# A change to a kernel

A Trainium2 kernel in raw Bass. Each change is traced through the code before it is run; then its result is given, and at the end why.

## The inputs

From the reference program:

~~~python
D_MODEL = 1024
BATCH = 1
SEQ = 512
DEPTH = 2
N_MIXERS = 2
N_CONV_LAYERS = (DEPTH + N_MIXERS - 1) // N_MIXERS
N_ATTN_LAYERS = DEPTH // N_MIXERS
NORM_EPS = 1e-6
CONV_WIDTH = 3
HEAD_DIM = 64
HEADS_PER_GROUP = D_MODEL // HEAD_DIM
DILATED_GROUPS = ((128, 1), (512, 4), (2048, 16))
N_ATTN_GROUPS = len(DILATED_GROUPS)
QKV_WIDTH = N_ATTN_GROUPS * 3 * HEADS_PER_GROUP * HEAD_DIM
ROPE_THETA = 10000.0
N_EXPERT_GROUPS = 4
EXPERTS_PER_GROUP = 4
N_EXPERTS = N_EXPERT_GROUPS * EXPERTS_PER_GROUP
FINE_TOP_K = 2
EXPERT_FF = D_MODEL // 2
kernel_name = "hybrid_shortconv_dilated_attn_hmoe"
_drawn_inputs = setup_inputs
def setup_inputs(seed: int = 0) -> dict:
    key = jax.random.key(seed)
    ks = jax.random.split(key, 20)
    f32 = jnp.float32
    nrm = lambda k, shape, s: jax.random.normal(k, shape, f32) * s
    d_s = D_MODEL ** -0.5
    return {
        "x": nrm(ks[0], (BATCH, SEQ, D_MODEL), 1.0),
        "positions": jnp.broadcast_to(jnp.arange(SEQ, dtype=jnp.int32), (BATCH, SEQ)),
        "norm_mix": 1.0 + nrm(ks[1], (DEPTH, D_MODEL), 0.05),
        "norm_ffn": 1.0 + nrm(ks[2], (DEPTH, D_MODEL), 0.05),
        "norm_final": 1.0 + nrm(ks[3], (D_MODEL,), 0.05),
        "conv_w_in": nrm(ks[4], (N_CONV_LAYERS, D_MODEL, 3 * D_MODEL), d_s),
        "conv_w": nrm(ks[5], (N_CONV_LAYERS, CONV_WIDTH, D_MODEL), CONV_WIDTH ** -0.5),
        "conv_w_out": nrm(ks[6], (N_CONV_LAYERS, D_MODEL, D_MODEL), d_s),
        "attn_w_qkv": nrm(ks[7], (N_ATTN_LAYERS, D_MODEL, QKV_WIDTH), d_s),
        "attn_w_o": nrm(ks[8], (N_ATTN_LAYERS, D_MODEL, D_MODEL), d_s),
        "w_coarse": nrm(ks[9], (DEPTH, D_MODEL, N_EXPERT_GROUPS), d_s),
        "b_coarse": nrm(ks[10], (DEPTH, N_EXPERT_GROUPS), 0.01),
        "w_fine": nrm(ks[11], (DEPTH, N_EXPERT_GROUPS, D_MODEL, EXPERTS_PER_GROUP), d_s),
        "b_fine": nrm(ks[12], (DEPTH, N_EXPERT_GROUPS, EXPERTS_PER_GROUP), 0.01),
        "w_gate": nrm(ks[13], (DEPTH, N_EXPERTS, D_MODEL, EXPERT_FF), d_s),
        "w_up": nrm(ks[14], (DEPTH, N_EXPERTS, D_MODEL, EXPERT_FF), d_s),
        "w_down": nrm(ks[15], (DEPTH, N_EXPERTS, EXPERT_FF, D_MODEL), EXPERT_FF ** -0.5),
    }
def setup_inputs(seed=0):
    import zlib
    import numpy as np
    out = dict(_drawn_inputs(seed))
    spreads = {}
    factors = {'b_coarse': 6.709, 'b_fine': 3.953}
    for name, (base, spread) in spreads.items():
        noise = np.random.default_rng([zlib.crc32(name.encode()), seed]).standard_normal(out[name].shape)
        drawn = base * np.exp(spread * noise) if base else spread * noise
        out[name] = __import__('jax').numpy.asarray(drawn.astype(out[name].dtype))
    for name, factor in factors.items():
        out[name] = (out[name] * factor).astype(out[name].dtype)
    return out
~~~

## The kernel

This version passes the check below. Parts that the changes do not touch are left out, as marked.

~~~python
from contextlib import ExitStack
import numpy as np
import concourse.bass as bass
from concourse import mybir
ALU = mybir.AluOpType
ACT = mybir.ActivationFunctionType
AX = mybir.AxisListType
F = mybir.dt.float32
FR = mybir.dt.float32r
BF = mybir.dt.bfloat16
I32 = mybir.dt.int32
P = 128
D = 1024
S = 512
NT = S // P
KD = D // P
FF = 512
KF = FF // P
NG, NPG = 4, 4
NE = NG * NPG
HD = 64
NATT = 3
KB = 1024
EPS = 1e-6
NEG = -1e30
CAND = NE * NT
MAX_ITEMS = NE + 2 * S // P
MIN_ITEMS = NE
ITEM_COLS = 32
KEYS = S + 2 * P
# ... lines 31 to 35 left out
def build(nc, x, positions, norm_mix, norm_ffn, norm_final, conv_w_in, conv_w, conv_w_out, attn_w_qkv,
# ... lines 37 to 52 left out
    with ExitStack() as ctx:
        base = -(-nc.sbuf_base // 64) * 64
        def at(name, shape, dt, off):
            return nc.alloc_sbuf_tensor_at(name, shape, dt, offset=base + int(off))
        A, B = 0, 16 * KB
        C = B + 32 * KB
        DR = C + 32 * KB
        E = DR + 24 * KB
        FG = E + int(72.25 * KB)
# ... lines 62 to 65 left out
        xT_hi_all = at("xT_hi_all", [P, KD, S], FR, B)
        xT_lo_all = at("xT_lo_all", [P, KD, S], FR, B + 16 * KB)
# ... lines 68 to 85 left out
        hn = [at(f"hn{i}", [P, D], F, FG + 4 * KB * i) for i in range(2)]
        gain = at("gain", [P, D], F, FG + 8 * KB)
# ... lines 88 to 97 left out
        def temp(name, shape, dt=F):
            n = 4 * int(np.prod(shape[1:]))
            t = at(name, shape, dt, rt_off[0])
            rt_off[0] += -(-n // 32) * 32
            assert rt_off[0] <= E + int(56.25 * KB)
            return t
        g_off = [G]
        def keep(name, shape, dt=F):
            n = (2 if dt == BF else 4) * int(np.prod(shape[1:]))
            t = at(name, shape, dt, g_off[0])
# ... lines 108 to 125 stand in the diff
        rstd = keep("rstd", [P, NT])
        neghalf = keep("neghalf", [P, 1])
# ... lines 128 to 130 left out
        gates = keep("gates", [P, 2, NT])
# ... lines 132 to 134 left out
        dest_col = keep("dest_col", [P, 1], I32)
        items = keep("items", [1, ITEM_COLS + 2], I32)
# ... lines 137 to 143 stand in the diff
        def start_temp(name, shape, dt=F):
            t = at(name, shape, dt, s_off[0])
            s_off[0] += -(-4 * int(np.prod(shape[1:])) // 32) * 32
            return t
# ... lines 148 to 155 left out
        row_i = start_temp("row_i", [P, 1], I32)
        row_m = start_temp("row_m", [P, 1], I32)
# ... lines 158 to 190 stand in the diff
        ps = ctx.enter_context(nc.psum_tensor("ps", [P, 8, 512], F))
        def sem(name):
            return ctx.enter_context(nc.semaphore(name))
        gain_in = sem("gain_in")
        x_in = [sem(f"x_in{r}") for r in range(NT)]
        sp_passed, pool_passed, dve_passed = sem("sp_passed"), sem("pool_passed"), sem("dve_passed")
        pos_in, conv_in = sem("pos_in"), sem("conv_in")
        router_in = sem("router_in")
# ... lines 199 to 204 left out
        ssq_ready, rstd_ready, hn_ready, h_ready = sem("ssq_ready"), sem("rstd_ready"), sem("hn_ready"), sem("h_ready")
        x_turned, x_hi, x_lo = sem("x_turned"), sem("x_hi"), sem("x_lo")
# ... lines 207 to 211 left out
        hn_stored = [sem(f"hn_stored{i}") for i in range(2)]
        out_stored = [sem(f"out_stored{i}") for i in range(2)]
        rope_in, rope_added, qk_turned, qkT_ready, v_ready = (
            sem("rope_in"), sem("rope_added"), sem("qk_turned"), sem("qkT_ready"), sem("v_ready"))
        pads_cleared = sem("pads_cleared")
        q_padded, inverted, scaled = sem("q_padded"), sem("inverted"), sem("scaled")
        scored, masked, expd, p_turned, pt_a, pt_b, pv_done, o_stored = (
# ... lines 219 to 224 stand in the diff
            sem("pos_done"), sem("onehots"), sem("list_step"), sem("valid_ready"),
            sem("rank_done"), sem("item_oh_ready"), sem("items_done"))
        routed = sem("routed")
        M = []
        for l in range(2):
            M.append({k: sem(f"m{l}_{k}") for k in (
# ... lines 231 to 255 left out
        def _(sp):
# ... lines 257 to 276 left out
            def later_weights(l):
                with sp.Fori(0, NE - 2) as i:
                    gate_up(l, i + 1, 4, i)
# ... lines 280 to 286 stand in the diff
                    down(l, expert(i), 8, i)
                down(l, expert(later), 4, later)
            def y_back(l):
                later = later_items(sp)
                sp.wait_ge(M[l]["ystored"], later * 16 + 16)
                sp.sem_inc(sp_passed, 1)
# ... lines 293 to 296 left out
            def qkv_unit(j, rev, chunk):
                col = (chunk % NATT) * (3 * D) + (chunk // NATT) * 512 + (j % 6 // 2) * D
                dense(U_QKV + j, rev, w_qkv_v[:, 4 * (j % 2):4 * (j % 2) + 4, bass.ds(col, 512)])
# ... lines 300 to 309 stand in the diff
            for r in range(NT):
                sp.dma_start(h[:, r, :], x_v[:, r, :]).then_inc(x_in[r], 16)
                if r == 0:
# ... lines 313 to 323 stand in the diff
                dense(U_OUT + j, 0, w_out_v[:, 4 * (j % 2):4 * (j % 2) + 4, 512 * (j // 2):512 * (j // 2) + 512])
            def store_rows(first):
                for r in range(NT):
                    sp.wait_ge(hn_ready, first + r + 1)
                    sp.dma_start(hn_dram[r * P:(r + 1) * P, :], hn[r % 2][:, :]).then_inc(hn_stored[r % 2], 16)
            sp.wait_ge(mix_lo, 8)
# ... lines 330 to 364 left out
        def _(pool):
            steps = [0]
            def after(ins):
                steps[0] += 1
                ins.then_inc(pool_step, 1)
                pool.wait_ge(pool_step, steps[0])
            def rstd_tile(first, r):
                pool.wait_ge(ssq_ready, first + r + 1)
                after(pool.tensor_scalar(msq[:, r:r + 1], ssq[:, r:r + 1], 1.0 / D, EPS, ALU.mult, ALU.add))
                pool.tensor_tensor(rstd[:, r:r + 1], msq[:, r:r + 1], neghalf[:, :], ALU.pow).then_inc(rstd_ready, 1)
            def rstd_tiles(first):
                for r in range(NT):
                    rstd_tile(first, r)
# ... lines 378 to 394 stand in the diff
            pool.iota(dest_id[:, :, :], pattern=[[S, 2], [P, NT]], base=-2 * S, channel_multiplier=1, allow_small_or_imprecise_dtypes=True)
            pool.iota(cand_c[:, :], pattern=[[0, 1]], base=0, channel_multiplier=1, allow_small_or_imprecise_dtypes=True)
            pool.iota(row_i[:, :], pattern=[[0, 1]], base=0, channel_multiplier=1)
            pool.iota(dil0[:, :, :], pattern=[[0, 32], [1, 4]], base=0, channel_multiplier=0,
                      allow_small_or_imprecise_dtypes=True).then_inc(consts_ready, 1)
            rstd_tiles(0)
            after(pool.memset(mask[:, :, :], 0.0))
            for r in range(NT):
# ... lines 403 to 405 left out
                after(pool.affine_select(out=win, in_=win, compare_op=ALU.is_ge, fill=NEG, base=P - r,
                                         pattern=[[1, NT], [4, P]], channel_multiplier=-4))
                last = pool.affine_select(out=mask[:, r, S:S + P], in_=mask[:, r, S:S + P], compare_op=ALU.is_ge,
                                          fill=NEG, base=0, pattern=[[-1, P]], channel_multiplier=1)
            pool.wait_ge(rows_ready, 1)
            for r in range(NT):
                last = pool.affine_select(out=mask[:, r, S + P:KEYS], in_=dil[:, :, :].rearrange("p b q -> p (b q)"),
                                          compare_op=ALU.is_ge, fill=NEG, base=0, pattern=[[-1, P]],
                                          channel_multiplier=1)
# ... lines 415 to 421 stand in the diff
                for stored in hn_stored:
# ... lines 423 to 456 left out
            def rope_sum(g4):
                for r in range(NT):
                    pool.wait_ge(rope_in, g4 + r + 1)
# ... lines 460 to 466 stand in the diff
                with pool.Fori(0, NATT) as g:
# ... lines 468 to 471 left out
                pool.wait_ge(qkT_ready, s * 24 + 24 + 4)
# ... lines 473 to 479 stand in the diff
        def _(act):
            def hi(uc, rev=0):
                act.wait_ge(raw_in[uc % RAW], rev * 32 + (uc // RAW + 1) * 16)
                act.wait_ge(unit_done, rev * 6 + uc + 1)
                act.activation(W_hi[uc % SPLIT][:, :, :], raw[uc % RAW][:, :, :], ACT.Copy).then_inc(split_hi, 1)
            def square(r, first, ready, count):
                act.wait_ge(ready, count)
                if first + r:
                    act.wait_ge(ssq_ready, first + r)
                act.activation(square_out[:, :], h[:, r, :], ACT.Square,
                               accum_out=ssq[:, r:r + 1]).then_inc(ssq_ready, 1)
            def turn_hi(stage, r):
                act.wait_ge(x_turned, 4 * min(stage, 3) + r + 1)
                act.activation(xT_hi_all[:, :, r * P:(r + 1) * P],
                               ps[:, 2 * r:2 * r + 2, :].rearrange("p a (k n) -> p (a k) n", n=P), ACT.Copy
                               ).then_inc(x_hi, 1)
            def squares_and_turn(stage, first, ready):
                for r in range(NT):
                    if r == NT - 1:
                        turn_hi(stage, 0)
                    square(r, first, *ready(r))
                for r in range(1, NT):
# ... lines 502 to 507 stand in the diff
                act.wait_ge(s["done"], rev * 6 + c + 1)
                act.activation(MW_hi[c % MSPLIT][:, :, :], m_raw[c % MRAW][:, :, :], ACT.Copy).then_inc(s["hi"], 1)
# ... lines 510 to 569 left out
            with act.Fori(0, 2) as c:
                for q in range(3):
                    hi(2 * q + 2, c)
                    for b in range(4):
                        if q == 0:
                            wait_in_block(act, c, 0, b)
                            act.activation(c_gate[:, b, :], ps[:, b, :], ACT.Copy).then_inc(c_ready, 1)
                        if q == 2:
                            act.wait_ge(gated, c * 4 + b + 1 + 4)
                            act.activation(mixT_hi[:, bass.ds(c * 4 + b, 1), :].rearrange("p a n -> p (a n)"),
                                           conv_o[:, b, :], ACT.Copy).then_inc(mix_hi, 1)
# ... lines 581 to 587 stand in the diff
            hi(U_QKV + 1)
            squares_and_turn(2, 8, lambda r: (h_ready, 4 + r + 1))
            def softmax_exp(w, s32):
                act.wait_ge(masked, s32 + w + 1 + 2)
                act.activation(prob[w % 2][:, :], prob[w % 2][:, :], ACT.Exp, bias=neg_max[:, w:w + 1],
                               scale=-1.0, accum_out=denom[:, w:w + 1]).then_inc(expd, 1)
# ... lines 594 to 636 left out
            for j in range(4):
                act.activation(xT_hi_all[:, 2 * j:2 * j + 2, :].rearrange("p a n -> p (a n)"), out_blocks(j), ACT.Copy
# ... lines 639 to 645 stand in the diff
                square(r, 16, h_ready, 12 + r + 1)
        @block.vector
        def _(dve):
            steps = [0]
            def after(ins):
                steps[0] += 1
                ins.then_inc(dve_step, 1)
                dve.wait_ge(dve_step, steps[0])
# ... lines 654 to 686 left out
            def turn_lo(stage, r):
                dve.wait_ge(x_hi, 4 * stage + r + 1)
                sl = slice(r * P, (r + 1) * P)
                dve.tensor_tensor(xT_lo_all[:, :, sl],
                                  ps[:, 2 * r:2 * r + 2, :].rearrange("p a (k n) -> p (a k) n", n=P),
                                  xT_hi_all[:, :, sl].bitcast(F), ALU.subtract).then_inc(x_lo, 1)
            def norm_and_turn(k, first, stage, made):
                for r in range(made, NT):
                    norm_row(k, first, r)
                    if r == NT - 1 and stage == 0:
                        lo(0)
                    if r >= 1:
# ... lines 699 to 799 stand in the diff
                dve.tensor_tensor(MW_lo[c % MSPLIT][:, :, :], m_raw[c % MRAW][:, :, :],
                                  MW_hi[c % MSPLIT][:, :, :].bitcast(F), ALU.subtract).then_inc(s["lo"], 1)
# ... lines 802 to 885 left out
            after(dve.tensor_scalar(row_m[:, :], row_i[:, :], 3, None, ALU.bitwise_and))
# ... lines 887 to 900 stand in the diff
                def link(ins, k):
                    ins.then_inc(dve_step, 1)
                    dve.wait_ge(dve_step, c * (4 * conv_chain) + (base_step + k + 1))
                for q in range(3):
# ... lines 905 to 929 left out
                    if q == 2:
                        for b in range(4):
# ... lines 932 to 934 left out
                            dve.tensor_tensor(dst, conv_o[:, b, :], src, ALU.subtract).then_inc(mix_lo, 1)
                    lo(2 * q + 3, c)
# ... lines 937 to 948 stand in the diff
            combine(0, 2, 8)
            router_split(1)
# ... lines 951 to 997 left out
            for j in range(4):
                dve.wait_ge(x_hi, 12 + j + 1)
                dve.tensor_tensor(xT_lo_all[:, 2 * j:2 * j + 2, :].rearrange("p a n -> p (a n)"), out_blocks(j),
                                  xT_hi_all[:, 2 * j:2 * j + 2, :].rearrange("p a n -> p (a n)").bitcast(F),
                                  ALU.subtract).then_inc(x_lo, 1)
            lo(54)
# ... lines 1004 to 1014 stand in the diff
        def _(pe):
            def turn_rows(first):
                for r in range(NT):
                    pe.wait_ge(hn_ready, first + r + 1)
                    for k in range(KD):
                        rows = hn[r % 2][:, k * P:(k + 1) * P]
                        ins = pe.transpose(ps[:, 2 * r + k // 4, (k % 4) * P:(k % 4 + 1) * P], rows, ident[:, :])
                    ins.then_inc(x_turned, 1)
            def project(u0, xh, xl, split, halves):
                for c in range(2):
                    for kh in range(2):
# ... lines 1026 to 1029 left out
                        for r in range(NT):
# ... lines 1031 to 1033 left out
                                              W_lo[u % 2][:, k, :], kh == 0 and k == 0, kh == 1 and k == 3)
                            if kh == 1 and r < NT - 1:
# ... lines 1036 to 1076 stand in the diff
                xl = xT_lo_all[:, 0:2, :].rearrange("p a (k n) -> p (a k) n", n=P)
                ah, al = (t[:, 2, :].rearrange("p (k n) -> p k n", n=P) for t in (xT_hi_all, xT_lo_all))
# ... lines 1079 to 1142 left out
            with pe.Fori(0, 2) as c:
                for q in range(3):
                    for kh in range(2):
                        uc = 2 * q + kh
                        pe.wait_ge(split_lo, c * 6 + RAW + uc + 1)
                        for b in range(4):
# ... lines 1149 to 1154 left out
                                              kh == 0 and k == 0, kh == 1 and k == 3)
                            if kh == 1 and b < 3:
# ... lines 1157 to 1163 stand in the diff
            pe.sem_inc(v_ready, 4)
            pe.sem_inc(rope_added, 2)
# ... lines 1166 to 1172 left out
            with pe.Fori(0, 2) as s:
# ... lines 1174 to 1231 left out
                for w in range(32):
# ... lines 1233 to 1239 left out
                    for n in range(6):
                        ins = pe.transpose(ps[:, 4 + n // 4, (n % 4) * P:(n % 4 + 1) * P],
                                           prob[w % 2][:, n * P:(n + 1) * P], ident[:, :])
# ... lines 1243 to 1249 stand in the diff
        "attn_w_o", "w_coarse", "b_coarse", "w_fine", "b_fine", "w_gate", "w_up", "w_down"]
def kernel(**inputs):
# ... lines 1252 to 1263 left out
~~~

## The check

Each version is built for the chip and then run in the instruction-level simulator with its race detector on. The run must end, and the outputs must be finite and agree with the reference within bounds. A version can fail by a data race, a semaphore race, a deadlock, NaN or inf, wrong values, a read of memory that it has not written, or a refusal by the build. The simulator fills memory that was never written with NaN and refuses most reads of bytes that still belong to an earlier tile.

## Change 1, to the kernel above

~~~diff
--- before.py
+++ after.py
@@ -108,18 +108,23 @@
             g_off[0] += -(-n // 32) * 32
             return t
         ident = keep("ident", [P, P])
-        below = keep("below", [P, P])
-        ones = keep("ones", [P, P])
+        ones_r = keep("ones_r", [P, P], FR)
+        ones = ones_r[:, :].bitcast(F)
         iota_f = keep("iota_f", [P, P])
         mask = keep("mask", [P, NT, KEYS], BF)
         cos_t = keep("cos_t", [P, NT, HD])
         sin_t = keep("sin_t", [P, NT, HD])
-        conv_rows = keep("conv_rows", [24, P])
         conv_c = keep("conv_c", [P, 24])
         wc_raw = keep("wc_raw", [P, KD, NG])
         wf_raw = keep("wf_raw", [P, NG, KD, NPG])
         wr2 = keep("wr2", [P, KD, 40], FR)
         wr = keep("wr", [P, KD, 20])
+        gain_p = keep("gain_p", [P, KD])
+        fold = keep("fold", [40, 20])
+        below_r = keep("below_r", [P, P], FR)
+        tie = keep("tie", [P, 16])
+        cand_at = keep("cand_at", [P, CAND])
+        earlier = keep("earlier", [CAND, CAND])
         bias_r = keep("bias_r", [P, 20])
         ssq = keep("ssq", [P, NT])
         msq = keep("msq", [P, NT])
@@ -137,7 +142,6 @@
         dest_id = keep("dest_id", [P, 2, NT])
         cand_j = keep("cand_j", [P, 1])
         cand_c = keep("cand_c", [P, 1])
-        rank4 = keep("rank4", [P, 4])
         exp512 = keep("exp512", [P, NE])
         assert base + g_off[0] <= nc.sbuf_usable_end, (base + g_off[0], nc.sbuf_usable_end)
         s_off = [E + int(56.25 * KB)]
@@ -158,33 +162,31 @@
         row_mf = start_temp("row_mf", [P, 1])
         dil = start_temp("dil", [P, 32, 4])
         dil0 = start_temp("dil0", [P, 32, 4])
-        lgT = at("lgT", [40, S], F, FG + 12 * KB)
+        below = start_temp("below", [P, P])
+        conv_rows = start_temp("conv_rows", [24, P])
+        cand_key = start_temp("cand_key", [P, CAND])
+        own_key = start_temp("own_key", [P, 1])
+        lgT = at("lgT", [40, S], F, E + int(48.25 * KB))
         lg = temp("lg", [P, NT, 20])
-        m1 = temp("m1", [P, NT])
-        m2 = temp("m2", [P, NT])
+        beats = at("beats", [P, NT * 5, 4, 4], F, FG + 8 * KB)
+        place = temp("place", [P, NT, 5, 4])
+        best = temp("best", [P, NT, 5])
         t4 = temp("t4", [P, NT, NG])
         oh_g = temp("oh_g", [P, NT, NG])
-        t16 = temp("t16", [P, NT, NG, NPG])
-        fsel = temp("fsel", [P, NT, NPG])
-        o1 = temp("o1", [P, NT, NPG])
-        o2 = temp("o2", [P, NT, NPG])
-        e1 = temp("e1", [P, NT, NG, NPG])
-        e2 = temp("e2", [P, NT, NG, NPG])
-        used = temp("used", [P, NT, NE])
+        e12 = temp("e12", [P, 2, NT, NE])
+        apart = temp("apart", [P, NT, NE])
+        used = temp("used", [P, NT, NE], FR)
+        slot_base = temp("slot_base", [P, NT, NE])
         row_count = temp("row_count", [P, NE])
-        row_counts = temp("row_counts", [P, NT, NE])
+        row_counts = temp("row_counts", [P, NE, NT], FR)
         ptop = temp("ptop", [P, NT])
         ex = temp("ex", [P, NT])
         rs = temp("rs", [P, NT])
-        slot_f = temp("slot_f", [P, 2, NT])
         slot_i = temp("slot_i", [P, 2, NT], I32)
         lane_i = temp("lane_i", [P, 2, NT], I32)
-        blk_i = temp("blk_i", [P, 2, NT], I32)
-        exp_i = temp("exp_i", [P, 2, NT], I32)
-        lane_f = temp("lane_f", [P, 2, NT])
         cand_f = temp("cand_f", [P, 2, NT])
-        lane_oh = [at(f"lane_oh{i}", [P, P], FR, FG + 14 * KB + 512 * i) for i in range(2)]
-        blk_oh = [temp(f"blk_oh{i}", [P, CAND], FR) for i in range(2)]
+        lane_oh = at("lane_oh", [P, 2, NT, P], FR, B + 28 * KB)
+        blk_oh = at("blk_oh", [P, 2, NT, CAND], FR, B + 26 * KB)
         valid = temp("valid", [P, 1])
         item_oh = temp("item_oh", [CAND, ITEM_COLS + 1])
         item_v = temp("item_v", [CAND, 1])
@@ -219,6 +221,7 @@
             sem("scored"), sem("masked"), sem("expd"), sem("p_turned"), sem("pt_a"), sem("pt_b"),
             sem("pv_done"), sem("o_stored"))
         logits_copied, logits_turned = sem("logits_copied"), sem("logits_turned")
+        row_scaled = sem("row_scaled")
         wr_ready, logits_done, ex_in, ex_out, used_ready = (
             sem("wr_ready"), sem("logits_done"), sem("ex_in"), sem("ex_out"), sem("used_ready"))
         pos_done, onehots, list_step, valid_ready, rank_done, item_oh_ready, items_done = (
@@ -280,7 +283,7 @@
                     down(l, i, 8, i)
                 sp.wait_ge(routed, 2 * l + 2)
                 def expert(i):
-                    return sp.value_load(items[0:1, bass.ds(i, 1)], min_val=0, max_val=CAND - 1) % NE
+                    return sp.value_load(items[0:1, bass.ds(i, 1)], min_val=0, max_val=CAND - 1) // NPG
                 later = later_items(sp)
                 with sp.Fori(NE - 2, later) as i:
                     gate_up(l, expert(i + 1), 4, i)
@@ -300,10 +303,12 @@
             def norm_gain(k):
                 sp.dma_start(gain[:, :], gains[k].to_broadcast([P, D])).then_inc(gain_in, 16)
             def router_weights(l):
-                sp.dma_start(wc_raw[:, :, :], w_coarse[l].rearrange("(p k) g -> p k g", k=KD)).then_inc(router_in, 16)
+                sp.dma_start(wc_raw[:, :, :], w_coarse[l].rearrange("(k p) g -> p k g", p=P)).then_inc(router_in, 16)
                 for g in range(NG):
-                    sp.dma_start(wf_raw[:, g, :, :], w_fine[l, g].rearrange("(p k) e -> p k e", k=KD)
+                    sp.dma_start(wf_raw[:, g, :, :], w_fine[l, g].rearrange("(k p) e -> p k e", p=P)
                                  ).then_inc(router_in, 16)
+                sp.dma_start(gain_p[:, :], norm_ffn[l].rearrange("(k p) -> p k", p=P),
+                             allow_slow_non_contiguous=True).then_inc(router_in, 16)
                 sp.dma_start(bias_r[:, 0:NG], b_coarse[l:l + 1, :].to_broadcast([P, NG])).then_inc(router_in, 16)
                 sp.dma_start(bias_r[:, NG:NG + NE], b_fine[l].rearrange("(o g) e -> o (g e)", o=1)
                              .to_broadcast([P, NE])).then_inc(router_in, 16)
@@ -313,11 +318,11 @@
                     norm_gain(0)
             sp.dma_start(pos_i[:, :], pos_v).then_inc(pos_in, 16)
             sp.dma_start(conv_rows[:, :], conv_w.rearrange("l t (j p) -> (l t j) p", p=P)).then_inc(conv_in, 16)
-            router_weights(0)
             with sp.Fori(0, 2) as c:
                 for q, col in enumerate((D, 2 * D, 0)):
                     for kh in range(2):
                         dense(2 * q + kh, c, w_in_v[:, 4 * kh:4 * kh + 4, bass.ds(c * 512 + col, 512)])
+            router_weights(0)
             sp.wait_ge(hn_ready, 4)
             norm_gain(1)
             for j in range(4):
@@ -378,17 +383,27 @@
             after(pool.memset(ident[:, :], 0.0))
             after(pool.affine_select(out=ident[:, :], in_=ident[:, :], compare_op=ALU.not_equal, fill=1.0, base=0,
                                      pattern=[[-1, P]], channel_multiplier=1))
-            pool.memset(ones[:, :], 1.0)
+            pool.memset(ones_r[:, :], 1.0)
             after(pool.memset(neghalf[:, :], -0.5))
             after(pool.affine_select(out=below[:, :], in_=ones[:, :], compare_op=ALU.is_gt, fill=0.0, base=0,
                                      pattern=[[1, P]], channel_multiplier=-1))
+            after(pool.tensor_copy(below_r[:, :], below[:, :]))
             inv = (np.float32(ROPE_THETA) ** (-np.arange(0, HD, 2, dtype=np.float32) / np.float32(HD))).astype(np.float32)
             for j in range(32):
                 last = pool.memset(inv_f[:, j:j + 1], float(inv[j]))
             last.then_inc(consts_ready, 1)
             pool.memset(u_pad[:, :, :, 0:1], 0.0)
-            for j in range(4):
-                pool.memset(rank4[:, j:j + 1], float(4 - j))
+            after(pool.memset(tie[:, :], 1.1754944e-38))
+            for j in range(1, 4):
+                pool.memset(tie[:, 4 * j:5 * j], 0.0)
+            after(pool.memset(fold[:, :], 0.0))
+            for j in range(2):
+                after(pool.affine_select(out=fold[:, :], in_=fold[:, :], compare_op=ALU.not_equal, fill=1.0,
+                                         base=-20 * j, pattern=[[-1, 20]], channel_multiplier=1))
+            pool.iota(cand_at[:, :], pattern=[[P, CAND]], base=0, channel_multiplier=0,
+                      allow_small_or_imprecise_dtypes=True)
+            pool.iota(cand_key[:, :], pattern=[[1, NE], [NE, NT]], base=0, channel_multiplier=0,
+                      allow_small_or_imprecise_dtypes=True)
             for e in range(NE):
                 pool.memset(exp512[:, e:e + 1], float(S * e))
             pool.iota(iota_f[:, :], pattern=[[1, P]], base=0, channel_multiplier=0, allow_small_or_imprecise_dtypes=True)
@@ -415,7 +430,7 @@
             last.then_inc(consts_ready, 1)
             def moe_rows(l):
                 s = M[l]
-                pool.wait_ge(x_lo, (8, 20)[l])
+                pool.wait_ge(logits_turned, 4 * l + 4)
                 pool.memset(x_rows[:, :], 0.0).then_inc(s["cleared"], 1)
                 pool.wait_ge(s["cleared"], 1)
                 pool.wait_ge(routed, 2 * l + 2)
@@ -460,7 +475,22 @@
                     pool.wait_ge(qk_turned, g4 + r + 1)
                     pool.tensor_tensor(qk_rot[:, r, :], rope_a[r % 2][:, :], rope_b[r % 2][:, :], ALU.add
                                        ).then_inc(rope_added, 1)
-            rstd_tiles(4)
+            def gain_row(first, r):
+                pool.wait_ge(row_scaled, first // 2 + r - 1)
+                row = hn[r % 2][:, :].rearrange("p (k q) -> p k q", k=KD)
+                pool.tensor_tensor(row, row, gain[:, :].rearrange("p (q k) -> p k q", k=KD), ALU.mult
+                                   ).then_inc(hn_ready, 1)
+            def router_rows(k, first):
+                pool.wait_ge(gain_in, 16 * (k + 1))
+                rstd_tile(first, 0)
+                rstd_tile(first, 1)
+                gain_row(first, 0)
+                rstd_tile(first, 2)
+                gain_row(first, 1)
+                rstd_tile(first, 3)
+                gain_row(first, 2)
+                gain_row(first, 3)
+            router_rows(1, 4)
             moe_rows(0)
             rstd_tiles(8)
             with pool.Fori(0, 2) as s:
@@ -473,7 +503,7 @@
                 pool.sem_inc(pool_passed, 1)
                 pool.memset(q_pad[0][HD:P, :, :], 0.0)
                 pool.memset(q_pad[1][0:HD, :, :], 0.0).then_inc(pads_cleared, 1)
-            rstd_tiles(12)
+            router_rows(3, 12)
             moe_rows(1)
             rstd_tiles(16)
         @block.scalar
@@ -502,6 +532,25 @@
                     if stage == 0 and r == 2:
                         hi(0)
                     turn_hi(stage, r)
+            def scale_row(l, r):
+                act.wait_ge(rstd_ready, 8 * l + 4 + r + 1)
+                if r >= 2:
+                    act.wait_ge(hn_stored[r % 2], 32 * l + 16)
+                act.activation(hn[r % 2][:, :].rearrange("p (k q) -> p k q", k=KD),
+                               h[:, r, :].rearrange("p (q k) -> p k q", k=KD), ACT.Copy, scale=rstd[:, r:r + 1]
+                               ).then_inc(row_scaled, 1)
+            def router_rows(l, stage):
+                first = 8 * l + 4
+                square(0, first, h_ready, 8 * l + 1)
+                square(1, first, h_ready, 8 * l + 2)
+                scale_row(l, 0)
+                square(2, first, h_ready, 8 * l + 3)
+                scale_row(l, 1)
+                for r in range(NT):
+                    turn_hi(stage, r)
+                square(3, first, h_ready, 8 * l + 4)
+                scale_row(l, 2)
+                scale_row(l, 3)
             def m_hi(l, c, rev):
                 s = M[l]
                 act.wait_ge(s["raw_in"][c % MRAW], rev * 16 + (c // MRAW + 1) * 16)
@@ -581,7 +630,7 @@
                     hi(2 * q + 3, c)
             hi(14)
             hi(15)
-            squares_and_turn(1, 4, lambda r: (h_ready, r + 1))
+            router_rows(0, 1)
             experts_begin(0)
             experts(0)
             hi(U_QKV)
@@ -639,7 +688,7 @@
                                ).then_inc(x_hi, 1)
             hi(54)
             hi(55)
-            squares_and_turn(4, 12, lambda r: (h_ready, 8 + r + 1))
+            router_rows(1, 4)
             experts_begin(1)
             experts(1)
             for r in range(NT):
@@ -699,101 +748,107 @@
                         turn_lo(stage, r - 1)
                 turn_lo(stage, NT - 1)
             def router_split(l):
-                dve.wait_ge(router_in, 16 * 7 * (l + 1))
-                dve.tensor_copy(wr[:, :, 0:NG], wc_raw[:, :, :])
-                after(dve.tensor_copy(wr[:, :, NG:20].rearrange("p k (g e) -> p k g e", g=NG),
-                                      wf_raw[:, :, :, :].rearrange("p g k e -> p k g e")))
+                dve.wait_ge(router_in, 16 * 8 * (l + 1))
+                dve.tensor_tensor(wr[:, :, 0:NG], wc_raw[:, :, :], gain_p[:, :].unsqueeze(2).to_broadcast([P, KD, NG]),
+                                  ALU.mult)
+                for g in range(NG):
+                    last = dve.tensor_tensor(wr[:, :, NG + NPG * g:NG + NPG * (g + 1)], wf_raw[:, g, :, :],
+                                             gain_p[:, :].unsqueeze(2).to_broadcast([P, KD, NPG]), ALU.mult)
+                after(last)
                 after(dve.tensor_copy(wr2[:, :, 0:20], wr[:, :, :]))
                 dve.tensor_tensor(wr2[:, :, 20:40], wr[:, :, :], wr2[:, :, 0:20].bitcast(F), ALU.subtract
                                   ).then_inc(wr_ready, 1)
             def bc(ap, n):
                 return ap.unsqueeze(len(ap.shape)).to_broadcast(list(ap.shape) + [n])
-            def first_max(o, vals, mx):
-                after(dve.tensor_reduce(mx[:, :], vals, AX.X, ALU.max))
-                after(dve.tensor_tensor(o, vals, bc(mx[:, :], 4), ALU.is_equal))
-                after(dve.tensor_tensor(o, o, rank4[:, :].unsqueeze(1).to_broadcast([P, NT, 4]), ALU.mult))
-                after(dve.tensor_reduce(rs[:, :], o, AX.X, ALU.max))
-                after(dve.tensor_tensor(o, o, bc(rs[:, :], 4), ALU.is_equal))
-            def route(l):
-                dve.wait_ge(logits_done, l + 1)
-                dve.tensor_copy(lgT[:, :], ps[0:40, 6, :]).then_inc(logits_copied, 1)
-                dve.wait_ge(logits_turned, l + 1)
-                parts = ps[:, 4, 0:40 * NT].rearrange("p (r n) -> p r n", r=NT)
-                after(dve.tensor_tensor(lg[:, :, :], parts[:, :, 20:40],
-                                        bias_r[:, :].unsqueeze(1).to_broadcast([P, NT, 20]), ALU.add))
-                after(dve.tensor_tensor(lg[:, :, :], parts[:, :, 0:20], lg[:, :, :], ALU.add))
-                coarse = lg[:, :, 0:NG]
-                first_max(oh_g[:, :, :], coarse, m1)
-                dve.tensor_tensor(t4[:, :, :], coarse, bc(m1[:, :], 4), ALU.subtract).then_inc(ex_in, 1)
-                after(dve.tensor_tensor(t16[:, :, :, :], lg[:, :, NG:20].rearrange("p r (g e) -> p r g e", g=NG),
-                                        bc(oh_g[:, :, :], NPG), ALU.mult))
-                after(dve.tensor_reduce(fsel[:, :, :], t16[:, :, :, :].rearrange("p r g e -> p r e g"), AX.X, ALU.add))
-                first_max(o1[:, :, :], fsel[:, :, :], m1)
-                after(dve.scalar_tensor_tensor(out=fsel[:, :, :], in0=o1[:, :, :], scalar=NEG, in1=fsel[:, :, :],
-                                               op0=ALU.mult, op1=ALU.add))
-                first_max(o2[:, :, :], fsel[:, :, :], m2)
-                dve.wait_ge(ex_out, 2 * l + 1)
-                dve.tensor_tensor(ex[:, :], m2[:, :], m1[:, :], ALU.subtract).then_inc(ex_in, 1)
-                after(dve.tensor_reduce(rs[:, :], t4[:, :, :], AX.X, ALU.add))
-                after(dve.reciprocal(ptop[:, :], rs[:, :]))
-                for o, ee in ((o1, e1), (o2, e2)):
-                    last = dve.tensor_tensor(ee[:, :, :, :], bc(oh_g[:, :, :], NPG),
-                                             o[:, :, :].unsqueeze(2).to_broadcast([P, NT, NG, NPG]), ALU.mult)
-                after(last)
-                dve.tensor_tensor(used[:, :, :], e1[:, :, :, :].rearrange("p r g e -> p r (g e)"),
-                                  e2[:, :, :, :].rearrange("p r g e -> p r (g e)"), ALU.add).then_inc(used_ready, 1)
+            def logits_copy(l, r):
+                dve.wait_ge(logits_done, 4 * l + r + 1)
+                dve.tensor_copy(lgT[:, r * P:(r + 1) * P], ps[0:40, 2 * r, 0:P]).then_inc(logits_copied, 1)
+            def logits_scale(l, r):
+                dve.wait_ge(rstd_ready, 8 * l + 4 + r + 1)
+                dve.wait_ge(logits_turned, 4 * l + r + 1)
+                return dve.scalar_tensor_tensor(out=lg[:, r, :], in0=ps[:, 2 * r + 1, 0:20],
+                                                scalar=rstd[:, r:r + 1], in1=bias_r[:, :], op0=ALU.mult, op1=ALU.add)
+            def route(l, stage):
+                for r in range(NT):
+                    turn_lo(stage, r)
+                for r in range(3):
+                    logits_copy(l, r)
+                logits_scale(l, 0)
+                logits_scale(l, 1)
+                logits_copy(l, 3)
+                logits_scale(l, 2)
+                after(logits_scale(l, 3))
+                fours = lg[:, :, :].rearrange("p r (g e) -> p (r g) e", e=4)
+                fine = lg[:, :, NG:20].rearrange("p r (g e) -> p r g e", g=NG)
+                places = place[:, :, :, :].rearrange("p r g e -> p (r g) e")
+                after(dve.tensor_tensor(beats[:, :, :, :], fours.unsqueeze(2).to_broadcast([P, NT * 5, 4, 4]),
+                                        bc(fours, 4), ALU.subtract))
+                after(dve.tensor_tensor(beats[:, :, :, :].rearrange("p n i j -> p n (i j)"),
+                                        beats[:, :, :, :].rearrange("p n i j -> p n (i j)"),
+                                        tie[:, :].unsqueeze(1).to_broadcast([P, NT * 5, 16]), ALU.is_ge))
+                after(dve.tensor_reduce(places, beats[:, :, :, :], AX.X, ALU.add))
+                after(dve.tensor_scalar(oh_g[:, :, :], place[:, :, 0, :], 0.0, None, ALU.is_equal))
+                def pick(o, level, op):
+                    return dve.scalar_tensor_tensor(out=o.rearrange("p r (g e) -> p r g e", g=NG), in0=place[:, :, 1:5, :],
+                                                    scalar=level, in1=bc(oh_g[:, :, :], NPG), op0=op, op1=ALU.mult)
+                pick(used[:, :, :], 2.0, ALU.is_lt).then_inc(used_ready, 1)
                 dve.wait_ge(used_ready, 2 * l + 1)
-                after(dve.tensor_reduce(row_count[:, :], used[:, :, :].rearrange("p r e -> p e r"), AX.X, ALU.add))
-                dve.tensor_copy(row_counts[:, :, :], row_count[:, :].unsqueeze(1).to_broadcast([P, NT, NE])
-                                ).then_inc(used_ready, 1)
-                dve.wait_ge(ex_out, 2 * l + 2)
-                after(dve.tensor_scalar(rs[:, :], ex[:, :], 1.0, None, ALU.add))
-                after(dve.reciprocal(rs[:, :], rs[:, :]))
-                after(dve.tensor_tensor(gates[:, 0, :], ptop[:, :], rs[:, :], ALU.mult))
-                after(dve.tensor_tensor(gates[:, 1, :], gates[:, 0, :], ex[:, :], ALU.mult))
+                after(dve.tensor_reduce(row_count[:, :], used[:, :, :].bitcast(F).rearrange("p r e -> p e r"), AX.X,
+                                        ALU.add))
+                dve.tensor_copy(row_counts[:, :, :], bc(row_count[:, :], NT)).then_inc(used_ready, 1)
+                pick(e12[:, 0], 0.0, ALU.is_equal)
+                after(pick(e12[:, 1], 1.0, ALU.is_equal))
+                after(dve.tensor_tensor(apart[:, :, :], e12[:, 1], e12[:, 0], ALU.subtract))
                 dve.wait_ge(pos_done, l + 1)
-                after(dve.tensor_tensor(used[:, :, :], ps[:, 5, 0:64].rearrange("p (r e) -> p r e", r=NT),
+                after(dve.tensor_tensor(slot_base[:, :, :], ps[:, 5, 0:64].rearrange("p (r e) -> p r e", r=NT),
                                         exp512[:, :].unsqueeze(1).to_broadcast([P, NT, NE]), ALU.add))
-                for c, ee in enumerate((e1, e2)):
-                    ev = ee[:, :, :, :].rearrange("p r g e -> p r (g e)")
-                    after(dve.tensor_tensor(ev, ev, used[:, :, :], ALU.mult))
-                    last = dve.tensor_reduce(slot_f[:, c, :], ev, AX.X, ALU.add)
-                after(last)
-                after(dve.tensor_copy(slot_i[:, :, :], slot_f[:, :, :]))
-                dve.tensor_scalar(lane_i[:, :, :], slot_i[:, :, :], P - 1, None, ALU.bitwise_and)
-                dve.tensor_scalar(exp_i[:, :, :], slot_i[:, :, :], 9, None, ALU.arith_shift_right)
-                after(dve.tensor_scalar(blk_i[:, :, :], slot_i[:, :, :], 7, NT - 1, ALU.arith_shift_right,
-                                        ALU.bitwise_and))
-                dve.tensor_copy(lane_f[:, :, :], lane_i[:, :, :])
-                dve.tensor_copy(slot_f[:, :, :], exp_i[:, :, :])
-                after(dve.tensor_copy(cand_f[:, :, :], blk_i[:, :, :]))
-                after(dve.scalar_tensor_tensor(out=cand_f[:, :, :], in0=cand_f[:, :, :], scalar=float(NE),
-                                               in1=slot_f[:, :, :], op0=ALU.mult, op1=ALU.add))
+                after(dve.tensor_tensor(e12[:, :, :, :], e12[:, :, :, :],
+                                        slot_base[:, :, :].unsqueeze(1).to_broadcast([P, 2, NT, NE]), ALU.mult))
+                after(dve.tensor_reduce(cand_f[:, :, :], e12[:, :, :, :], AX.X, ALU.add))
+                after(dve.tensor_copy(slot_i[:, :, :], cand_f[:, :, :]))
+                after(dve.tensor_scalar(lane_i[:, :, :], slot_i[:, :, :], P - 1, None, ALU.bitwise_and))
                 dve.tensor_scalar(valid[0:CAND, :], ps[0:CAND, 6, 0:1], cand_j[0:CAND, :], None, ALU.is_gt
                                   ).then_inc(valid_ready, 1)
-                for n in range(8):
-                    r, c = n // 2, n % 2
-                    if n == 4:
+                after(dve.tensor_tensor(cand_f[:, :, :], cand_f[:, :, :], lane_i[:, :, :], ALU.subtract))
+                for c in range(2):
+                    dve.tensor_tensor(lane_oh[:, c], iota_f[:, :].unsqueeze(1).to_broadcast([P, NT, P]),
+                                      bc(lane_i[:, c], P), ALU.is_equal)
+                    after(dve.tensor_tensor(blk_oh[:, c], cand_at[:, :].unsqueeze(1).to_broadcast([P, NT, CAND]),
+                                            bc(cand_f[:, c], CAND), ALU.is_equal))
+                    dve.tensor_tensor(blk_oh[:, c], blk_oh[:, c].bitcast(F), bc(dest_id[:, c], CAND), ALU.mult
+                                      ).then_inc(onehots, 1)
+                    if c == 0:
                         dve.wait_ge(rank_done, l + 1)
                         dve.wait_ge(valid_ready, l + 1)
                         after(dve.tensor_copy(item_v[:, :], ps[0:CAND, 7, 0:1]))
                         dve.tensor_scalar(item_oh[:, 0:ITEM_COLS], iota_f[0:CAND, 0:ITEM_COLS], item_v[:, :],
                                           valid[0:CAND, :], ALU.is_equal, ALU.mult).then_inc(item_oh_ready, 1)
-                    if n >= 2:
-                        dve.wait_ge(list_step, 8 * l + n - 1)
-                    dve.tensor_scalar(lane_oh[n % 2][:, :], iota_f[:, :], lane_f[:, c, r:r + 1], None, ALU.is_equal)
-                    dve.tensor_scalar(blk_oh[n % 2][:, :], iota_f[:, 0:CAND], cand_f[:, c, r:r + 1],
-                                      dest_id[:, c, r:r + 1], ALU.is_equal, ALU.mult).then_inc(onehots, 1)
                 dve.wait_ge(items_done, l + 1)
                 dve.tensor_scalar(items[:, ITEM_COLS:ITEM_COLS + 1], ps[0:1, 6, 64 + ITEM_COLS:65 + ITEM_COLS],
                                   -1.0, None, ALU.add)
                 dve.tensor_scalar(items[:, ITEM_COLS + 1:], ps[0:1, 6, 64 + ITEM_COLS:65 + ITEM_COLS],
                                   -2.0, None, ALU.add)
                 dve.tensor_copy(items[:, 0:ITEM_COLS], ps[0:1, 6, 64:64 + ITEM_COLS]).then_inc(routed, 1)
-                dve.wait_ge(list_step, 8 * l + 8)
+                dve.wait_ge(list_step, l + 1)
                 after(dve.tensor_scalar(dest_list[:, :], ps[:, 5, 128:128 + CAND], float(2 * S), None, ALU.add))
                 dve.tensor_scalar(tok_list[:, :], dest_list[:, :], 2 * S + S - 1, None, ALU.bitwise_and
                                   ).then_inc(routed, 1)
+                after(dve.tensor_reduce(best[:, :, :].rearrange("p r g -> p (r g)"), fours, AX.X, ALU.max))
+                dve.tensor_tensor(t4[:, :, :], lg[:, :, 0:NG], bc(best[:, :, 0], 4), ALU.subtract).then_inc(ex_in, 1)
+                after(dve.tensor_tensor(apart[:, :, :].rearrange("p r (g e) -> p r g e", g=NG),
+                                        apart[:, :, :].rearrange("p r (g e) -> p r g e", g=NG), fine, ALU.mult))
+                dve.tensor_reduce(ex[:, :], apart[:, :, :], AX.X, ALU.add).then_inc(ex_in, 1)
+                m_lo(l, 0, 0)
+                m_lo(l, 1, 0)
+                m_lo(l, 2, 0)
+                dve.wait_ge(ex_out, 2 * l + 1)
+                after(dve.tensor_reduce(rs[:, :], t4[:, :, :], AX.X, ALU.add))
+                after(dve.reciprocal(ptop[:, :], rs[:, :]))
+                dve.wait_ge(ex_out, 2 * l + 2)
+                after(dve.tensor_scalar(rs[:, :], ex[:, :], 1.0, None, ALU.add))
+                after(dve.reciprocal(rs[:, :], rs[:, :]))
+                after(dve.tensor_tensor(gates[:, 0, :], ptop[:, :], rs[:, :], ALU.mult))
+                after(dve.tensor_tensor(gates[:, 1, :], gates[:, 0, :], ex[:, :], ALU.mult))
             def m_lo(l, c, rev):
                 s = M[l]
                 dve.wait_ge(s["hi"], rev * 6 + c + 1)
@@ -887,14 +942,16 @@
             after(dve.tensor_copy(row_mf[:, :], row_m[:, :]))
             after(dve.tensor_scalar(dil0[:, :, :], dil0[:, :, :], row_mf[:, :], None, ALU.is_equal))
             dve.tensor_scalar(dil[:, :, :], dil0[:, :, :], -NEG, NEG, ALU.mult, ALU.add).then_inc(rows_ready, 1)
-            after(dve.tensor_scalar(row_m[:, :], row_i[:, :], 4, None, ALU.arith_shift_right))
+            dve.tensor_scalar(cand_j[:, :], row_mf[:, :], float(P), -0.5, ALU.mult, ALU.add)
+            after(dve.tensor_scalar(row_m[:, :], row_i[:, :], 2, None, ALU.arith_shift_right))
+            after(dve.tensor_scalar(own_key[:, :], row_mf[:, :], float(NE), None, ALU.mult))
             after(dve.tensor_copy(row_mf[:, :], row_m[:, :]))
-            dve.tensor_scalar(cand_j[:, :], row_mf[:, :], float(P), -0.5, ALU.mult, ALU.add)
+            after(dve.tensor_tensor(own_key[:, :], own_key[:, :], row_mf[:, :], ALU.add))
+            after(dve.tensor_scalar(earlier[:, :], cand_key[0:CAND, :], own_key[0:CAND, :], None, ALU.is_gt))
             dve.wait_ge(trig_done, 1)
             for half, sign in ((0, -1.0), (32, 1.0)):
                 dve.tensor_copy(cos_t[:, :, half:half + 32], trig[:, 1])
                 after(dve.tensor_scalar(sin_t[:, :, half:half + 32], trig[:, 0], sign, None, ALU.mult))
-            router_split(0)
             base_step = steps[0]
             conv_chain = 5
             with dve.Fori(0, 2) as c:
@@ -937,12 +994,9 @@
             steps[0] = base_step + 2 * 4 * conv_chain
             lo(14)
             lo(15)
+            router_split(0)
             residual_add(0, U_OUT)
-            norm_and_turn(1, 4, 1, 0)
-            for c in range(2):
-                m_lo(0, c, 0)
-            route(0)
-            m_lo(0, 2, 0)
+            route(0, 1)
             experts(0)
             lo(U_QKV)
             lo(U_QKV + 1)
@@ -1004,11 +1058,7 @@
             lo(55)
             dve.wait_ge(h_back, 16)
             residual_add(1, U_O)
-            norm_and_turn(3, 12, 4, 0)
-            for c in range(2):
-                m_lo(1, c, 0)
-            route(1)
-            m_lo(1, 2, 0)
+            route(1, 4)
             experts(1)
             combine(1, 4, 16)
         @block.tensor
@@ -1036,41 +1086,57 @@
                                 ins.then_inc(proj_done, 1)
                         ins.then_inc(unit_done, 1)
             def router(l):
+                for r in range(NT):
+                    pe.wait_ge(h_ready, 8 * l + r + 1)
+                    for k in range(KD):
+                        ins = pe.transpose(ps[:, 2 * r + k // 4, (k % 4) * P:(k % 4 + 1) * P],
+                                           h[:, r, k * P:(k + 1) * P], ident[:, :])
+                    ins.then_inc(x_turned, 1)
                 pe.wait_ge(wr_ready, l + 1)
-                pe.wait_ge(x_lo, (4 if l == 0 else 16) + 4)
-                for k in range(KD):
-                    for n, xt in enumerate((xT_hi_all, xT_lo_all)):
-                        ins = pe.matmul(ps[0:40, 6, :], wr2[:, k, :], xt[:, k, :], start=(k == 0 and n == 0),
-                                        stop=(k == KD - 1 and n == 1))
-                ins.then_inc(logits_done, 1)
-                pe.wait_ge(logits_copied, l + 1)
-                for r in range(NT):
-                    ins = pe.transpose(ps[:, 4, 40 * r:40 * r + 40], lgT[:, r * P:(r + 1) * P], ident[0:40, 0:40])
-                ins.then_inc(logits_turned, 1)
+                def logits(r):
+                    pe.wait_ge(x_lo, (4 if l == 0 else 16) + r + 1)
+                    for k in range(KD):
+                        for n, xt in enumerate((xT_hi_all, xT_lo_all)):
+                            ins = pe.matmul(ps[0:40, 2 * r, 0:P], wr2[:, k, :], xt[:, k, r * P:(r + 1) * P],
+                                            start=(k == 0 and n == 0), stop=(k == KD - 1 and n == 1))
+                    ins.then_inc(logits_done, 1)
+                def turn_logits(r):
+                    pe.wait_ge(logits_copied, 4 * l + r + 1)
+                    pe.matmul(ps[:, 2 * r + 1, 0:20], lgT[:, r * P:(r + 1) * P], fold[:, :], start=True, stop=True
+                              ).then_inc(logits_turned, 1)
+                logits(0)
+                logits(1)
+                logits(2)
+                turn_logits(0)
+                turn_logits(1)
+                logits(3)
+                turn_logits(2)
+                turn_logits(3)
                 pe.wait_ge(used_ready, 2 * l + 1)
-                pe.matmul(ps[:, 5, 0:NT * NE], below[:, :], used[:, :, :].rearrange("p r e -> p (r e)"), start=True,
+                pe.matmul(ps[:, 5, 0:NT * NE], below_r[:, :], used[:, :, :].rearrange("p r e -> p (r e)"), start=True,
                           stop=False)
                 for q in range(NT - 1):
-                    pe.matmul(ps[:, 5, NE * (q + 1):NT * NE], ones[:, :],
+                    pe.matmul(ps[:, 5, NE * (q + 1):NT * NE], ones_r[:, :],
                               used[:, q, :].unsqueeze(1).to_broadcast([P, NT - 1 - q, NE]), start=False,
                               stop=(q == NT - 2))
                 pe.wait_ge(used_ready, 2 * l + 2)
-                pe.matmul(ps[0:CAND, 6, 0:1], row_counts[:, :, :].rearrange("p j e -> p (j e)"), ones[:, 0:1],
+                pe.matmul(ps[0:CAND, 6, 0:2], row_counts[:, :, :].rearrange("p e j -> p (e j)"), ones_r[:, 0:2],
                           start=True, stop=True).then_inc(pos_done, 1)
                 pe.wait_ge(valid_ready, l + 1)
-                pe.matmul(ps[0:CAND, 7, 0:1], below[0:CAND, 0:CAND], valid[0:CAND, :], start=True, stop=True
+                pe.matmul(ps[0:CAND, 7, 0:1], earlier[:, :], valid[0:CAND, :], start=True, stop=True
                           ).then_inc(rank_done, 1)
-                for n in range(8):
-                    if n == 4:
+                for c in range(2):
+                    pe.wait_ge(onehots, 2 * l + c + 1)
+                    for r in range(NT):
+                        ins = pe.matmul(ps[:, 5, 128:128 + CAND], lane_oh[:, c, r, :], blk_oh[:, c, r, :],
+                                        start=(c + r == 0), stop=(c == 1 and r == NT - 1))
+                    if c == 0:
                         pe.wait_ge(item_oh_ready, l + 1)
                         pe.matmul(ps[0:1, 6, 64:64 + ITEM_COLS], cand_c[0:CAND, :], item_oh[:, 0:ITEM_COLS],
                                   start=True, stop=True)
                         pe.matmul(ps[0:1, 6, 64 + ITEM_COLS:65 + ITEM_COLS], valid[0:CAND, :], ones[0:CAND, 0:1],
                                   start=True, stop=True).then_inc(items_done, 1)
-                    pe.wait_ge(onehots, 8 * l + n + 1)
-                    ins = pe.matmul(ps[:, 5, 128:128 + CAND], lane_oh[n % 2][:, :], blk_oh[n % 2][:, :],
-                                    start=(n == 0), stop=(n == 7))
-                    ins.then_inc(list_step, 1)
+                ins.then_inc(list_step, 1)
             def experts(l):
                 s = M[l]
                 xh = xT_hi_all[:, 0:2, :].rearrange("p a (k n) -> p (a k) n", n=P)
@@ -1157,7 +1223,6 @@
                                 ins.then_inc(block_done, 1)
                         ins.then_inc(unit_done, 1)
             project(U_OUT, mixT_hi, mixT_lo, mix_lo, (5, 8))
-            turn_rows(4)
             router(0)
             experts(0)
             turn_rows(8)
@@ -1243,7 +1308,6 @@
                     ins.then_inc(p_turned, 1)
                 weighted(31)
             project(U_O, xT_hi_all, xT_lo_all, x_lo, (14, 16))
-            turn_rows(12)
             router(1)
             experts(1)
 _INS = ["x", "positions", "norm_mix", "norm_ffn", "norm_final", "conv_w_in", "conv_w", "conv_w_out", "attn_w_qkv",
~~~

### Trace

1. Hunks in order.
 - Keeps: `below`, `ones`, `conv_rows`, `rank4` leave; `ones_r`, `gain_p`, `fold`, `below_r`, `tie`, `cand_at`, `earlier` arrive.
 - Starts/temps: `below`, `conv_rows`, `cand_key`, `own_key` in the start area; `lgT` at E+48.25 KB; `beats` at FG+8 KB; `lane_oh` at B+28 KB, `blk_oh` at B+26 KB; several temps replaced.
 - New semaphore `row_scaled`. SP: `// NPG`, weights in `(k p)` layout, `gain_p` load, later `router_weights(0)`.
 - Pool: new constants, `moe_rows` waits `logits_turned`, `gain_row`/`router_rows`.
 - ACT: `scale_row`/`router_rows`. DVE: new `router_split`, `route`, `earlier`; `norm_and_turn` calls go. PE: `router` transposes `h` itself, logits per row, fold matmul, two-batch list; `turn_rows(4)` and `turn_rows(12)` go.

2. Space. Keeps lose 512+512+32 = 1056 bytes and gain 32 (`gain_p`) + 96 (`fold`) + 512 + 64 + 256 + 256 = 1216, a growth of 160 bytes. The base of the total lies in left-out lines, so it cannot be formed. Whether `lgT` at E+48.25 KB meets a temp depends on `rt_off[0]`, also left out.

3. Candidate numbering. `row_counts` is `[P, NE, NT]`, so candidate = 4e + j. `cand_at` holds 128·candidate, and slot − lane = 512e + 128j = 128(4e+j), which matches. `cand_j` uses `row_mf` while it still holds `row_i & 3`, giving 128j − 0.5. `own_key` = 16(c&3) + (c>>2); `cand_key` at (e,j) is e + 16j, the same key. `// NPG` recovers e. Consistent.

4. Ranking. Does the tie table select the first of equals? `beats[i,j]` is value j − value i compared with `tie[4i+j]`. `memset(tie[:, 4 * j:5 * j], 0.0)` for j=1 clears entry 4, for j=3 clears 12..14: exactly the earlier indices. The diagonal 0 ≥ 1.18e-38 is false. Place 0 is the maximum, place below 2 the top two. This closes.

5. Math of the fold. `fold` has ones at p = c and p = c+20, so the matmul sums the hi and lo halves of `lgT`. Scaling by `rstd` with the gain in `wr` gives the normalised logits plus bias. The rows of `h` and weights are both in `(k p)` order. For the stored rows, source column q·8+k goes to k·128+q in both `scale_row` and `gain_row`; whether consumers expect that permutation rests on the left-out `norm_row`.

6. PSUM. Row r is transposed into banks 2r and 2r+1. Logits of row r rewrite bank 2r only after `x_lo` r+1, and `turn_logits` rewrites bank 2r+1 later still. Bank 5's position group starts after `used_ready`, which follows DVE's reads of banks 5 and 7. The list group in bank 5 starts after `onehots`, which follows the `slot_base` read. Bank 6 is reused only after `valid_ready` or `item_oh_ready`. These close. PE's first transposes now wait only `h_ready` 8l+r+1, not `hn_ready`; whether a later row's projection is still in those banks depends on the left-out bank choice of `project` and `residual_add`. With banks 4c+r and c outermost, row 0 needs 0,1 and row 2 needs 4,5, all read by then; this cannot be settled.

7. `lane_oh` and `blk_oh` cover B+26..B+32 KB, which is `xT_lo_all` k=5..7. Could PE still read it? `logits(3)` precedes `turn_logits(3)` on PE, matmuls complete in order according to the Trainium skill's TensorE page, and DVE waits `logits_turned` 4l+4 before those writes. Closed.

8. Semaphore counts. l=0 gives `row_scaled` thresholds 4//2 + r − 1 = r+1: 1,2,3,4. l=1 gives 12//2 + r − 1 = r+5. `scale_row` r=2 waits `hn_stored[0]` 16 (l=0), posted after row 0's store; r=3 waits `hn_stored[1]` 16; l=1 uses 48. Router loads: 1+4+1+2 = 8, matching `16 * 8`. `onehots` 2 per layer, `list_step` 1, `logits_copied` 4: all match. PE's issue order logits 0,1,2, turn 0,1, logits 3, turn 2,3 meets DVE's copy 0,1,2, scale 0,1, copy 3, scale 2,3 with no cycle. ACT's squares and Pool's `rstd_tile` order (0,1,gain 0,2,gain 1,3,gain 2,gain 3) also advance, since `scale_row(2)` needs only row 0 stored.

9. Operands. New DVE operations have at most three free dimensions and start at partition 0; PSUM reads are one per instruction. Pool touches only SBUF. FR operands `below_r`, `ones_r`, `used`, `row_counts` are written through FR names. No illegal operand is visible.

10. `beats` at FG+8 KB. `gain = at("gain", [P, D], F, FG + 8 * KB)` starts at the same byte. `beats` is 20·16·4 = 1280 bytes, so it covers `gain` columns 0..319. Is `gain` dead when `beats` is written? Its reader is now Pool: `pool.tensor_tensor(row, row, gain[:, :].rearrange(...), ALU.mult)`, for rows 0 to 3, over all columns.

11. Waits DVE has passed before writing `beats`: `x_hi` four rows, `logits_done`, `rstd_ready` 8l+8, `logits_turned` 4l+4. The fourth `rstd_ready` comes from `rstd_tile(first, 3)`, which Pool issues before `gain_row(first, 2)` and `gain_row(first, 3)`. So it covers no gain read of rows 2 and 3.

12. Could another chain cover them? `x_hi` comes from ACT's `turn_hi`, all four issued before `square(3)`, `scale_row(2)` and `scale_row(3)`. PE's chain (`h_ready`, `wr_ready`, `x_lo`, `logits_copied`) includes no `hn_ready`. Nothing in `route` waits for `hn_ready` or `hn_stored`. DVE's write therefore has no order against Pool's last two reads.

13. Timing leans the same way. `gain_row(2)` waits for `scale_row(2)`, which waits for a store of row 0 behind about 2 µs of DMA fixed cost (the Trainium skill's DMA page), after ACT's four turns and the last square. `gain_row(3)` follows another 1024-column two-input Pool operation. DVE meanwhile needs only the small logits steps after `rstd` of row 3. The overlap of FG+8 KB is thus unordered in every schedule, and if DVE is first, rows 2 and 3 are multiplied by score differences rather than gains.

14. Weighing. The first-met fault is the unordered `beats` write against the Pool reads of `gain` in layer 0, repeated in layer 1. It needs no hidden line: both addresses and every wait between them are printed. Wrong stored rows would be a consequence that the race detector should precede. The PSUM and space points remain unsettled but weaker. The forecast is a data race.

Verdict before the run: it fails with a data race (chance of passing: 8 in 100).

### Result

The version was refused by the build.

~~~text
AssertionError: memset: ap has dtype dt.float32r, which MEMSET cannot write (the compiler back end fails NEFF generation with NCC_IXCG864, an ISA check); memset a float32 bitcast of the access pattern instead, ap.bitcast(dt.float32), which fills it with the constant's float32 bits (a float32r matmul truncates the low 12 mantissa bits of whatever the tile holds)
  line 1325, in kernel: build(nc, *args, out)
  line 369, in build: @block.gpsimd
  line 386, in _: pool.memset(ones_r[:, :], 1.0)
~~~

## Trying a fix

The build stops at line 386, `pool.memset(ones_r[:, :], 1.0)`, because MEMSET cannot write `dt.float32r`. The change replaced `ones`, formerly a float32 tensor, by `ones_r = keep("ones_r", [P, P], FR)` and turned the memset to the new name; that memset line is the fault. A repair can write the same bytes through a float32 access pattern, while the matmuls keep their `ones_r` operand. The change already prints that view, `ones = ones_r[:, :].bitcast(F)`, and the `affine_select` for `below` reads through it. The value 1.0 has zero low mantissa bits, so the truncation named in the message loses nothing. The printed memsets of `neghalf`, `tie`, `fold` and `exp512` fill float32 tensors; `below_r` is written by `tensor_copy`, so none of these has this slip.

~~~diff
--- before.py
+++ after.py
@@ -384,5 +384,5 @@
             after(pool.affine_select(out=ident[:, :], in_=ident[:, :], compare_op=ALU.not_equal, fill=1.0, base=0,
                                      pattern=[[-1, P]], channel_multiplier=1))
-            pool.memset(ones_r[:, :], 1.0)
+            pool.memset(ones[:, :], 1.0)
             after(pool.memset(neghalf[:, :], -0.5))
             after(pool.affine_select(out=below[:, :], in_=ones[:, :], compare_op=ALU.is_gt, fill=0.0, base=0,
~~~

The float32 view removes the refused dtype and changes no address, count or space total. The refusal hid everything after it, however. Steps 10 to 12 still hold: `beats` overlaps `gain`, and no printed wait of DVE covers Pool's `gain_row` reads of rows 2 and 3. A data race there is the likely next result, with the left-out temp and bank layouts as smaller risks. Chance of passing: 12 in 100.

The patched version read memory that it had not written, or went out of bounds.

~~~text
RuntimeError: Attempt to read data for sbuf tensor gain_87 (id: 44) accessed memory that's potentially conflicting with
  - beats_155 (line 56, 
~~~

### A second try, on top of the first

The first try cured the refusal: the version builds and runs, and a fault it hid now shows. The message is cut after `beats_155`, but it names `gain_87` as the tensor read and `beats` as the conflicting one; line 56 is the allocation helper. Both start at FG+8 KB, and `beats` covers 20·16·4 = 1280 bytes. Steps 10 to 12 hold: DVE writes `beats` after `rstd_ready` 8l+8 and `logits_turned` 4l+4, neither ordered after `gain_row` of rows 2 and 3. Waiting for those reads would leave open a later gain load under `beats`, so `beats` is moved instead. B+24 KB is k=4 of `xT_lo_all`, below `blk_oh` at B+26 KB. Its last printed readers are the logits matmuls, which `logits_turned` 4l+4 covers; the experts read only k=0..2.

~~~diff
--- before.py
+++ after.py
@@ -169,5 +169,5 @@
         lgT = at("lgT", [40, S], F, E + int(48.25 * KB))
         lg = temp("lg", [P, NT, 20])
-        beats = at("beats", [P, NT * 5, 4, 4], F, FG + 8 * KB)
+        beats = at("beats", [P, NT * 5, 4, 4], F, B + 24 * KB)
         place = temp("place", [P, NT, 5, 4])
         best = temp("best", [P, NT, 5])
~~~

`beats` then shares no byte with `gain`, and its 1280 bytes end before `blk_oh`. DVE has waited for all four logits turns before the first write, and the last read precedes `routed`; no semaphore count changes. The new risk is a left-out tile in B+24 KB that is live during routing. The larger risk is a further hidden fault, such as `lgT` at E+48.25 KB against a temp, or a PSUM bank still being read when `h` is transposed. Chance of passing: 57 in 100.

The patched version passed the check.

The pass confirms both hunks together, in the simulator and not on a chip: the float32 fill is accepted, and `beats` at B+24 KB shares no byte with `gain`. The patch cures both faults and gives up no part of the change. It adds no wait. That no left-out tile is live at B+24 KB was a guess, as was the later gain load under `beats`; the pass bears out the place, not that load.

## Why change 1 failed

The deciding rule comes from the build's own message: MEMSET cannot write a tile under a float32r name. Before the change the fill went to `keep("ones", [P, P])`, whose default dtype is F, and that declaration protected it.

The second rule: two tiles placed on the same bytes need an order between the last read of one and the first write of the other. Before the change `gain` had no such neighbour among the printed tiles, since `lgT` and `lane_oh` began at FG+12 KB and FG+14 KB, past its 4 KB.

On a chip. The build refuses this version, so no program exists and nothing reaches a chip.

The trace in hindsight. Step 9 went wrong. It listed `ones_r` among operands "written through FR names" and closed with "No illegal operand is visible", without asking which instruction writes it. The declaration with `FR` and the memset under that name are both printed; `below_r` beside it is written by `tensor_copy`.

Steps 10 to 12 named the second fault, which the first result could not test because the build stopped first. The first try's run then stopped on the same two tiles, as a refused read of conflicting bytes and not as the data race that step 14 forecast, and the patched version, with `beats` moved, passes. Step 14 ranked the race first although any build refusal comes before it. Step 13's "in every schedule" describes missing order, while its timing claim was not measured. Its "multiplied by score differences rather than gains" is too broad: `beats` covers only columns 0..319 of `gain`, and after the `is_ge` step it holds zeros and ones.

Step 6 is wrong that bank 6 "is reused only after `valid_ready` or `item_oh_ready`". The row-count matmul into `ps[0:CAND, 6, 0:2]` waits for `used_ready` 2l+2, which DVE posts after its `logits_copy` of row 3 from that bank, so the order still holds.

To carry over. When a change redeclares a tile as float32r, check every instruction that writes it under that name, and look for a memset in particular, before weighing faults that need the kernel to run.
